# A change to a kernel

A Trainium2 kernel in Tile. Each change is traced through the code before it is run; then its result is given, and at the end why.

## The inputs

From the reference program:

~~~python
D_MODEL = 1024
BATCH = 1
SEQ = 256
DEPTH = 1
CONV_CH = D_MODEL // 2
CONV_K = 31
CONV_GROUPS = 8
POOL_CH = D_MODEL // 2
POOL_WINDOWS = (2, 4, 8, 16)
N_POOL_GROUPS = len(POOL_WINDOWS)
POOL_GROUP_CH = POOL_CH // N_POOL_GROUPS
POOL_GROUP_OUT = D_MODEL // N_POOL_GROUPS
N_BRANCH = 2
COL_A_VAL = CONV_CH
COL_A_GATE = 2 * CONV_CH
COL_POOL = 2 * CONV_CH + POOL_CH
COL_GATE_A = COL_POOL + D_MODEL
IN_COLS = COL_POOL + N_BRANCH * D_MODEL
D_FF = ((8 * D_MODEL // 3 + 127) // 128) * 128
FFN_K = 3
ALPHA = (2.0 * DEPTH) ** 0.25
BETA = (8.0 * DEPTH) ** -0.25
LN_EPS = 1e-5
N_MOD = 6
DEPTH_2 = 2
N_MIXERS = 3
GDN_DK = 128
GDN_DV = 128
GDN_HEADS = D_MODEL // GDN_DK
GDN_CONV = 4
GDN_CHUNK = 64
GDN_QK = GDN_HEADS * GDN_DK
GDN_V = GDN_HEADS * GDN_DV
GDN_IN = 2 * GDN_QK + 2 * GDN_V + 2 * GDN_HEADS
MOBA_DH = 128
MOBA_HEADS = D_MODEL // MOBA_DH
MOBA_BLOCK = 256
MOBA_TOPK = 3
MOBA_QBLOCK = 16
ROPE_THETA = 500000.0
ROPE_DIMS = MOBA_DH // 4
RET_DK = 256
def setup_inputs(seed=0):
    out = dict(first_inputs(seed))
    for name, value in second_inputs(seed + 1).items():
        if name != "x":
            out[name + "_2"] = value
    return out
def setup_inputs(seed=0):
    import zlib
    import numpy as np
    out = dict(_drawn_inputs(seed))
    spreads = {}
    factors = {'b_ada': 8.0,
     'b_dw_a': 8.0,
     'ln_a_g': 8.0,
     'ln_a_b': 49.013,
     'pool_scale': 8.0,
     'b_dw_f': 8.0,
     'a_norm_g_2': 22.712}
    for name, (base, spread) in spreads.items():
        noise = np.random.default_rng([zlib.crc32(name.encode()), seed]).standard_normal(out[name].shape)
        drawn = base * np.exp(spread * noise) if base else spread * noise
        out[name] = jnp.asarray(drawn.astype(out[name].dtype))
    for name, factor in factors.items():
        out[name] = (out[name] * factor).astype(out[name].dtype)
    return out
~~~

## The kernel

This version passes the check below. Parts that the changes do not touch are left out, as marked.

~~~python
from contextlib import ExitStack
import numpy as np
import concourse.bass as bass
import concourse.tile as tile
from concourse import mybir
from concourse._compat import with_exitstack
F32 = mybir.dt.float32
F32R = mybir.dt.float32r
AF = mybir.ActivationFunctionType
OP = mybir.AluOpType
PSUM = bass.MemoryType.PSUM
S = 256
D = 1024
KT = D // 128
CONV_K = 31
POOL_WINDOWS = (2, 4, 8, 16)
ALPHA = 2.0 ** 0.25
ALPHA2 = 4.0 ** 0.25
DFF = 2816
FT = DFF // 128
# ... lines 21 to 24 left out
C_ID, C_U, C_US, C_NM, C_CS = 0, 128, 256, 384, 512
C_PW = C_CS + 512
C_W = C_PW + 3
C_BAND = C_W
C_ALL = C_BAND + 4 * 384
def const_table():
    t = np.zeros((128, C_ALL), np.float32)
    i = np.arange(128)
    t[:, C_ID:C_ID + 128] = np.eye(128)
    t[:, C_U:C_U + 128] = i[:, None] <= i[None, :]
    t[:, C_US:C_US + 128] = i[:, None] > i[None, :]
    t[:, C_NM:C_NM + 128] = np.where(i[None, :] >= i[:, None], 0.0, -BIG)
    p = np.arange(S)
    for g, w in enumerate(POOL_WINDOWS):
        band = (p[:, None] <= p[None, :]) & (p[:, None] > p[None, :] - w)
        band = band / np.minimum(p + 1, w)[None, :] - np.eye(S)
# ... lines 41 to 43 left out
    inv = np.power(np.float32(500000.0), -np.arange(16, dtype=np.float32) / np.float32(16))
    ang = np.arange(S, dtype=np.float32)[None, :] * inv.astype(np.float32)[:, None]
    co, si = np.cos(ang).astype(np.float32), np.sin(ang).astype(np.float32)
    t[0:16, C_CS:C_CS + 256] = co
    t[16:32, C_CS:C_CS + 256] = co
    t[0:16, C_CS + 256:C_CS + 512] = -si
# ... lines 50 to 62 stand in the diff
        self.subs = [Sub(self, i, axis) for i in range(2 if axis else 1)]
        self.loaded = False
class Sub:
    def __init__(self, chunk, i, axis):
        self.chunk, self.i, self.axis = chunk, i, axis
        self.split = self.done = False
class Stream:
    def __init__(self, nc, ctx, tc, chunks, R, H, LA):
        self.nc, self.ch, self.R, self.H, self.LA = nc, chunks, R, H, LA
        self.raw_p = ctx.enter_context(tc.tile_pool(name="raw", bufs=R))
        self.hi_p = ctx.enter_context(tc.tile_pool(name="whi", bufs=H))
        self.lo_p = ctx.enter_context(tc.tile_pool(name="wlo", bufs=H))
        self.subs = [u for c in chunks for u in c.subs]
        self.ssub = [(i, u) for i, u in enumerate(self.subs) if u.chunk.kind == "s"]
        self.raws = [c for c in chunks if c.kind != "d"]
        self.pos = self.nl = self.nr = self.ns = 0
        self.held = [0, 0]
# ... lines 80 to 84 left out
    def _load(self, c):
        if c.kind == "d":
            if c.side is None:
                c.view = self.wd.tile([128, 1024], F32, tag="wd", name="wd", bufs=4)
            else:
                c.view = self.slot(c.side, [128, 1024], F32, "wd")
            self.nc.sync.dma_start(c.view, c.parts[0][1])
        else:
            c.raw = self.raw_p.tile([128, 2048], F32, tag="raw", name="raw")
            c.view = c.raw[:, 0:c.a * c.b].rearrange("p (a b) -> p a b", a=c.a)
            for sl, src in c.parts:
                self.nc.sync.dma_start(c.view if sl is None else c.view[:, :, sl], src)
        c.loaded = True
    def _split(self, u):
        c = u.chunk
        na, nb = c.a, c.b
        raw = c.view
# ... lines 102 to 104 left out
        elif u.axis == "k":
# ... lines 106 to 151 left out
class Side:
    def __init__(self):
        self.tasks = []
    def add(self, gen):
        self.tasks.append([gen, 1])
    def tick(self):
        for t in list(self.tasks):
            t[1] -= 1
            if t[1] <= 0:
                try:
                    t[1] = next(t[0]) or 1
                except StopIteration:
                    self.tasks.remove(t)
# ... lines 165 to 167 left out
class HL:
    def __init__(self, pairs, per):
        self.pairs, self.per = pairs, per
    def _at(self, w, kt, n):
        t = self.pairs[kt // self.per][w]
        i = kt % self.per
        return t[:, i, :] if n == 1 else t[:, i:i + n, :]
    def h(self, kt, n=1):
        return self._at(0, kt, n)
    def l(self, kt, n=1):
        return self._at(1, kt, n)
@with_exitstack
def model_kernel(ctx, tc, a, R=3, H=6, LA=4):
    nc = tc.nc
    v_, s_, g_, t_ = nc.vector, nc.scalar, nc.gpsimd, nc.tensor
# ... lines 183 to 186 left out
    def add(kind, w, r0, nk, c0, n, axis=None):
        chunks.append(Chunk([(None, wsrc(w, r0, nk, c0, n))], nk, n, kind, axis))
    def add_T(w, c0, kind="s"):
        add(kind, w, 0, KT, c0, 256, "n")
    def add_N(w, nchunk, kind="s"):
        for j in range(nchunk):
            add(kind, w, j * 256, 2, 0, D, "k")
    def add_N512(w, c0, c1, kind="f"):
        for kk in range(2):
            chunks.append(Chunk([(slice(0, 256), wsrc(w, kk * 512, 4, c0, 256)),
                                 (slice(256, 512), wsrc(w, kk * 512, 4, c1, 256))] if c1 != c0 + 256 else
                                [(None, wsrc(w, kk * 512, 4, c0, 512))], 4, 512, kind, "k"))
    w_ada, w_in = a["w_ada"][0], a["w_in"][0]
    def ffn_chunks(w13, w2):
        add_N512(w13, 0, DFF)
        for j in range(1, 11):
            add_T(w13, j * 256)
            add_T(w13, DFF + j * 256)
        add_N(w2, 11)
    for j in range(6, 14):
        add_T(w_in, j * 256, "f")
    chunks.append(Chunk([(None, a["w_pool"][0].rearrange("g p n -> p g n"))], 4, 256, "f", "k"))
    for j in range(2):
        add("f", a["w_pw_a"][0], 0, 4, j * 512, 512, "n")
    for j in range(8):
        add("d", a["w_out"][0], j * 128, 1, 0, D)
        chunks[-1].parts = [(None, a["w_out"][0][j * 128:(j + 1) * 128, :])]
        chunks[-1].side = None if j < 4 else j % 2
    ffn_chunks(a["w_up"][0], a["w_down"][0])
# ... lines 216 to 227 stand in the diff
    add_N512(bq, 2 * D, 2 * D + 256)
    for j in range(4):
        add_T(bq, j * 256)
        add_T(bq, D + j * 256)
    add_N512(bq, 2 * D + 512, 2 * D + 768, "s")
    add_N(a["b_w_out_2"][0], 4)
    ffn_chunks(a["f_w13_2"][1], a["f_w2_2"][1])
    const = ctx.enter_context(tc.tile_pool(name="const", bufs=1))
    xp = ctx.enter_context(tc.tile_pool(name="xp", bufs=1))
    gbp = ctx.enter_context(tc.tile_pool(name="gbp", bufs=1))
    hhp = ctx.enter_context(tc.tile_pool(name="hhp", bufs=1))
    sm = ctx.enter_context(tc.tile_pool(name="sm", bufs=4))
    psA = ctx.enter_context(tc.tile_pool(name="psA", bufs=4, space=PSUM))
    psB = ctx.enter_context(tc.tile_pool(name="psB", bufs=4, space=PSUM))
    def bank_a(name="acc"):
        return psA.tile([128, 512], F32, tag="acc", name=name)
    def bank_b(name="pb"):
        return psB.tile([128, 512], F32, tag="pb", name=name)
    ct = const.tile([128, C_W], F32, name="ct")
    cT = const.tile([128, 8], F32, name="cT")
    x = xp.tile([128, 2, D], F32, name="x")
    ident = ct[:, C_ID:C_ID + 128]
    U = ct[:, C_U:C_U + 128]
    US = ct[:, C_US:C_US + 128]
# ... lines 252 to 258 stand in the diff
    b_adaT = cols[:, 0:48]
    b_dwaT = cols[:, 48:52]
    lnagT = cols[:, 52:56]
    lnabT = cols[:, 56:60]
    pscT = cols[:, 60:68]
# ... lines 264 to 270 left out
    side = Side()
    tick = side.tick
    GB = {}
    def load_gb(key, gsrc, bsrc):
        gt = gbp.tile([128, D], F32, tag="g", name="gt")
        bt = gbp.tile([128, D], F32, tag="b", name="bt")
# ... lines 277 to 279 left out
    ROW = {}
    def fold(acc, w, k):
        if k == 0:
            v_.tensor_scalar(acc, w, cT[:, 0:1], None, op0=OP.mult)
        else:
            v_.scalar_tensor_tensor(acc, w, cT[:, k:k + 1], acc, OP.mult, OP.add)
    def ada_cols(acc, n, t, plus):
        pb = bank_b("mod")
# ... lines 288 to 293 left out
    def ada_row_start(m, pool):
        ROW[m] = pool.tile([128, D], F32, tag="row", name="row", bufs=1)
        nc.sync.dma_start(ROW[m], a["b_ada"][0][m * D:(m + 1) * D].partition_broadcast(128))
    def ada_row(acc, m, c0, n):
        pb = bank_b("row")
# ... lines 299 to 304 left out
    def ln_stats(y):
        st = sm.tile([128, 2, 6], F32, tag="st", name="st")
# ... lines 307 to 311 left out
    def h_tiles():
        X = HL([(hhp.tile([128, KT, 256], F32R, tag="hh", name="hh"),
                 hhp.tile([128, KT, 256], F32R, tag="hl", name="hl"))], KT)
        X.f = hhp.tile([128, KT, 256], F32, tag="hf", name="hf")
        return X
    def hl_write(dh, dl, src):
        s_.activation(dh, src, AF.Copy)
        v_.tensor_sub(dl, src, dh.bitcast(F32))
    def to_T(src, half, X, mod=None):
        ts = slice(half * 128, (half + 1) * 128)
        for b in range(2):
            pb = bank_b("tp")
            for i in range(4):
                kt = b * 4 + i
                t_.transpose(pb[:, i * 128:(i + 1) * 128], src[:, kt * 128:(kt + 1) * 128], ident)
            p3 = pb.rearrange("p (k t) -> p k t", k=4)
            if mod is None:
                s_.activation(X.f[:, b * 4:b * 4 + 4, ts], p3, AF.Copy)
                continue
            for i in range(4):
                kt = b * 4 + i
                sc, sh = (modT[:, m + kt:m + kt + 1] for m in mod)
                if b:
                    v_.tensor_scalar(X.f[:, kt, ts], p3[:, i, :], sc, sh, OP.mult, OP.add)
                else:
                    s_.activation(X.f[:, kt, ts], p3[:, i, :], AF.Identity, scale=sc, bias=sh)
    def split_X(X, half):
        ts = slice(half * 128, (half + 1) * 128)
# ... lines 340 to 353 left out
    def pair_T(X, f32=False):
        pb = bank_b()
# ... lines 356 to 365 left out
    def mm_N(out, wh, wl, X, kt, half, first, last):
        ts = slice(half * 128, (half + 1) * 128)
        lh, ll = X.h(kt)[:, ts], X.l(kt)[:, ts]
        t_.matmul(out, lh, wh, start=first, stop=False)
        t_.matmul(out, lh, wl, start=False, stop=False)
        t_.matmul(out, ll, wh, start=False, stop=last)
    def stage_N(X, nk, tail, part1, part2, f32=False, before=None, drain=True, early=None):
        acc = [[bank_a() for _ in range(2)] for _ in range(2)]
# ... lines 374 to 392 left out
        if drain:
            side.drain()
        held = [None] * tail
# ... lines 396 to 428 left out
    def group_N512(X, mid, evict):
        us = []
        accs = [bank_a("n0"), bank_a("n1")]
        for half in range(2):
            ts = slice(half * 128, (half + 1) * 128)
# ... lines 434 to 467 left out
    def res_part1(half, b, acc, gb, alpha, row=None, pool=None):
        xs = x[:, half, :]
        if b == 0:
            RS[half] = sm.tile([128, 2, 6], F32, tag="st", name="st")
        sl = slice(b * 512, (b + 1) * 512)
        src = acc
        if row is not None:
            src = pool.tile([128, 512], F32, tag="gm", name="gm", bufs=2)
            v_.tensor_mul(src, acc, row[:, sl])
        v_.scalar_tensor_tensor(xs[:, sl], xs[:, sl], alpha, src, OP.mult, OP.add)
        v_.bn_stats(RS[half][:, b, :], xs[:, sl])
        if b == 1:
            mv = sm.tile([128, 4], F32, tag="mv", name="mv")
            v_.bn_aggr(mv[:, 0:2], RS[half])
            mean, rstd = rstd_of(mv)
            ln_affine(half, gb, mean, rstd)
    with tc.tile_pool(name="blk1", bufs=1) as b1:
        with tc.tile_pool(name="pro", bufs=1) as pro:
# ... lines 486 to 508 left out
                t = W.raw_p.tile([128, 8, 256], F32, tag="raw", name="adak")
# ... lines 510 to 533 left out
            hF = hhp.tile([128, KT, 256], F32, tag="hf", name="hF")
# ... lines 535 to 546 left out
            st = {}
# ... lines 548 to 636 left out
            def p2(pb):
                return pb.rearrange("p (i t) -> p i t", i=2)
# ... lines 639 to 737 left out
            class MG:
                def __getitem__(self, i):
                    p, k, ts = i
                    return mg[k // 4][p, k % 4, ts]
            X = h_tiles()
# ... lines 743 to 751 left out
            def up2(half):
                side.drain()
                to_T(st[half], half, X, (32, 24))
            mid = stage_N(MG(), 8, 8, up1, up2, f32=True, drain=False, early=EARLY)
# ... lines 756 to 763 left out
        with tc.tile_pool(name="ff", bufs=2) as ff, tc.tile_pool(name="fh", bufs=1) as fp:
# ... lines 765 to 775 left out
            def up_first():
# ... lines 777 to 785 left out
                o0, o1 = otile(0), otile(1)
# ... lines 787 to 789 left out
            def row_gen():
# ... lines 791 to 799 left out
                for j in range(4):
                    ac = b1.tile([128, 512], F32, tag="ada", name="acc", bufs=4)
                    for i in range(2):
                        t = ld.pop(2 * j + i)
                        for k in range(4):
                            kk = i * 4 + k
# ... lines 806 to 833 left out
            X = h_tiles()
            side.add(row)
            mid = stage_N(f, FT, 4, lambda half, b, acc: res_part1(half, b, acc, "ln2", ALPHA, row=ROW[5], pool=b1),
                          lambda half: to_T(x[:, half, :], half, X))
    def ffn(X, mid, gb, last, gkey, gsrc):
        with tc.tile_pool(name="ff2", bufs=2) as ff, tc.tile_pool(name="fh2", bufs=1) as fp:
# ... lines 840 to 846 left out
            def first():
                bk = bank_a("ut")
                for half in range(2):
                    for i in range(2):
                        c0 = i * 256 + half * 128
                        t_.transpose(bk[:, c0:c0 + 128], nt[half][:, i * 128:(i + 1) * 128], ident)
                    if half == 0:
                        yield 2
                hl_write(f.h(0, 2), f.l(0, 2), bk.rearrange("p (i t) -> p i t", i=2))
            group_N512(X, mid, ev)
            load_gb(gb, *gsrc)
            side.add(first())
            for j in range(1, 11):
# ... lines 860 to 864 left out
                hl_write(f.h(2 * j, 2), f.l(2 * j, 2), sg.rearrange("p (i t) -> p i t", i=2))
            out = None if last else h_tiles()
            def p1(half, b, acc):
                res_part1(half, b, acc, gb, ALPHA2)
                if last and b == 1:
                    nc.sync.dma_start(a["out"][0, half * 128:(half + 1) * 128, :], x[:, half, :])
            mid = stage_N(f, FT, 4, p1, (lambda half: None) if last else (lambda half: to_T(x[:, half, :], half, out)))
        return out, mid
    def hv(pb):
        return pb.rearrange("p (h t) -> p h t", h=4)
    fine[0] = True
    with tc.tile_pool(name="gd", bufs=1) as gd:
        dtb = gd.tile([128, 8], F32, name="dtb")
        nc.sync.dma_start(dtb, a["a_dt_bias_2"][0].partition_broadcast(128))
        nal = gd.tile([128, 8], F32, name="nal")
        nc.sync.dma_start(nal, a["a_a_log_2"][0].partition_broadcast(128))
        ngb = gd.tile([128, 128], F32, name="ngb")
        nc.sync.dma_start(ngb, a["a_norm_g_2"][0].partition_broadcast(128))
        zg = gd.tile([128, 2, 8, 128], F32, name="zg")
        def z_group(j, mid):
            def evict(half, p):
                z4 = zg[:, half, j * 4:j * 4 + 4, :]
                s_.activation(z4, hv(p), AF.Silu)
                g_.tensor_tensor(z4, z4, ngb[:, None, :].to_broadcast([128, 4, 128]), OP.mult)
            group_N512(X, mid, evict)
        z_group(0, mid)
        load_gb("l1a", a["ln1_g_2"][0], a["ln1_b_2"][0])
        def small(name):
            return gd.tile([128, 2, 8], F32, name=name)
        beta, e1, xa, nx, e2, den, sv, s2, pl, gg = (small(n) for n in
                                                     ("beta", "e1", "xa", "nx", "e2", "den", "sv", "s2", "pl", "gg"))
# ... lines 896 to 903 stand in the diff
        for k in range(KT):
            o = pba[0:16, 0:256]
            t_.matmul(o, u.wh[:, k, :], X.h(k), start=(k == 0), stop=False)
            t_.matmul(o, u.wh[:, k, :], X.l(k), start=False, stop=False)
            t_.matmul(o, u.wl[:, k, :], X.h(k), start=False, stop=(k == KT - 1))
        W.done(u)
        baT = gd.tile([16, 256], F32, name="baT")
        s_.activation(baT, pba[0:16, 0:256], AF.Copy)
        s_.activation(nal, nal, AF.Exp)
        def gates_gen():
            yield YG1
            pb = bank_b("bat")
            for half in range(2):
                t_.transpose(pb[:, half * 16:half * 16 + 16], baT[:, half * 128:(half + 1) * 128], ident[0:16, 0:16])
            ba = gd.tile([128, 2, 16], F32, name="ba")
            v_.tensor_copy(ba, pb[:, 0:32].rearrange("p (h n) -> p h n", h=2))
            s_.activation(e1, ba[:, :, 0:8], AF.Exp, scale=-1.0)
            v_.tensor_tensor(xa, ba[:, :, 8:16], dtb[:, None, :].to_broadcast([128, 2, 8]), OP.add)
            v_.scalar_tensor_tensor(nx, xa, -1.0, xa, OP.mult, OP.min)
            s_.activation(e2, nx, AF.Exp)
            v_.tensor_scalar(e1, e1, 1.0, None, op0=OP.add)
            v_.reciprocal(beta, e1)
            yield 2
            v_.tensor_scalar(den, e2, 2.0, None, op0=OP.add)
# ... lines 928 to 938 stand in the diff
            pg = bank_b("pg")
            t_.matmul(pg[:, 0:16], U, gg.rearrange("p a b -> p (a b)"), start=True, stop=True)
            t_.matmul(pg[:, 16:24], US, gg[:, 0, :], start=True, stop=True)
            v_.tensor_copy(gc, pg[:, 0:24])
            for q in range(2):
                for half in range(2):
                    yield YG3
                    pb = bank_b("gr")
                    for i in range(4):
                        h = q * 4 + i
                        t_.matmul(pb[:, i * 128:(i + 1) * 128], gg[:, half, h:h + 1].to_broadcast([128, 128]), U,
                                  start=True, stop=True)
# ... lines 951 to 962 stand in the diff
        def conv4(tile0, out):
            pb = pair_T(X)
            ps = [pb[:, i * 256:(i + 1) * 256] for i in range(2)]
            for i in range(2):
                s_.activation(out[:, i, :], ps[i], AF.Copy, scale=aconvT[:, 3, tile0 + i:tile0 + i + 1])
            for sh in (1, 2, 3):
                for i in range(2):
                    t = tile0 + i
                    v_.scalar_tensor_tensor(out[:, i, sh:256], ps[i][:, 0:256 - sh], aconvT[:, 3 - sh, t:t + 1],
                                            out[:, i, sh:256], OP.mult, OP.add)
            s_.activation(out, out, AF.Silu)
        def pair_gen(j, qk):
            sqt = gd.tile([128, 2, 2, 256], F32, tag="sqt", name="sqt", bufs=1)
            for m in range(2):
                s_.activation(sqt[:, m], qk[:, m], AF.Square)
            while not st.get(("E", j // 2)):
                yield 1
            yield YP1
            pss = bank_a("pss")
            for m in range(2):
                for half in range(2):
                    for i in range(2):
                        cc = m * 4 + half * 2 + i
                        t_.matmul(pss[:, cc:cc + 1], sqt[:, m, i, half * 128:(half + 1) * 128], ones[:, 0:1],
                                  start=True, stop=True)
            hs = slice(2 * j, 2 * j + 2)
            v_.tensor_scalar(ssb[:, j, :], pss[:, 0:8], NORM_EPS, None, op0=OP.add)
            s4 = ssb[:, j, :].rearrange("p (a h i) -> p a h i", a=2, h=2)
            rc = sm.tile([128, 2, 2], F32, tag="rc", name="rc")
            v_.reciprocal(rc, s4[:, 1])
            g_.tensor_tensor(rk[:, :, hs], s4[:, 1], phalf[:, None, :].to_broadcast([128, 2, 2]), OP.pow)
            v_.tensor_scalar(rq[:, :, hs], s4[:, 0], 128.0 * NORM_EPS, None, op0=OP.mult)
            v_.tensor_mul(rho[:, :, hs], rc, beta[:, :, hs])
            qT, kT = qk[:, 0], qk[:, 1]
# ... lines 997 to 1060 stand in the diff
                tj = TL[:, :, j:j + 1, 0:w].to_broadcast([128, 2, n, w])
                tv = tmp[:, 0:2 * n * w].rearrange("p (s n w) -> p s n w", s=2, w=w)
# ... lines 1063 to 1079 stand in the diff
                t_.matmul(pb[:, cs[i]], lhs(i), rhs(i), start=True, stop=True)
            return pb
# ... lines 1082 to 1090 stand in the diff
                junk = gd.tile([128, 128], F32, tag="junk", name="junk", bufs=2)
                s_.activation(junk, p[:, cs[i]], AF.Square, accum_out=mss[:, half, q * 4 + i:q * 4 + i + 1])
            m = mss[:, half, q * 4:q * 4 + 4]
            v_.scalar_tensor_tensor(m, m, 1.0 / 128, rq[:, half, q * 4:q * 4 + 4], OP.mult, OP.add)
            g_.tensor_tensor(m, m, mhalf.to_broadcast([128, 4]), OP.pow)
        def scale_o(q, half):
            o = gd.tile([128, 4, 128], F32, tag="og", name="og", bufs=2)
            for i in H4:
                h = q * 4 + i
                v_.scalar_tensor_tensor(o[:, i, :], po[q, half][:, cs[i]], mss[:, half, h:h + 1], zg[:, half, h, :],
                                        OP.mult, OP.mult)
            og[q, half] = o
        def put_o(q, half):
            pb = bank_b("ot")
# ... lines 1105 to 1217 stand in the diff
            for i in range(2):
                for half in range(2):
                    cc = (i * 2 + half) * 128
                    t_.transpose(pb[:, cc:cc + 128], vT[:, i, half * 128:(half + 1) * 128], ident)
            for i in range(2):
                for half in range(2):
                    h = 2 * j + i
# ... lines 1225 to 1241 stand in the diff
        vN = mo.tile([128, 2, 8, 128], F32, name="vN")
        def v_group(j, mid):
            group_N512(X, mid, lambda half, p: s_.activation(vN[:, half, j * 4:j * 4 + 4, :], hv(p), AF.Copy))
        v_group(0, mid)
        load_gb("l1b", a["ln1_g_2"][1], a["ln1_b_2"][1])
        oT = HL([(mo.tile([128, KT, 256], F32R, name="oh"), mo.tile([128, KT, 256], F32R, name="ol"))], KT)
        msk = mo.tile([128, 3, 128], F32, name="msk")
        g_.memset(msk[:, 1, :], 0.0)
        pm = bank_b()
        t_.transpose(pm[:, 0:128], NM, ident)
# ... lines 1252 to 1254 left out
        scale = 128.0 ** -0.5
        cs_b = ct[0:32, None, C_CS:C_CS + 256].to_broadcast([32, 2, 256])
        sn_b = ct[0:32, None, C_CS + 256:C_CS + 512].to_broadcast([32, 2, 256])
        st = {"v": 1}
        def rope(out):
            pb = pair_T(X)
            p3 = pb.rearrange("p (i t) -> p i t", i=2)
            s_.activation(out, p3, AF.Copy)
            t1 = mo.tile([32, 2, 256], F32, tag="t1", name="t1", bufs=2)
# ... lines 1264 to 1267 left out
        def head_gen(h, qT, kT):
            yield 1
            pb = bank_b("sc")
            t_.matmul(pb[:, 0:128], qT[:, 0:128], kT[:, 0:128], start=True, stop=True)
            t_.matmul(pb[:, 128:384], qT[:, 128:256], kT, start=True, stop=True)
            p3 = pb[:, 0:384].rearrange("p (b t) -> p b t", b=3)
            sc = mo.tile([128, 3, 128], F32, tag="sc", name="sc", bufs=4)
# ... lines 1275 to 1278 left out
            v_.tensor_scalar(mx[:, 4:6], mx[:, 0:2], -scale, None, op0=OP.mult)
            s_.activation(sc[:, 0, :], sc[:, 0, :], AF.Exp, scale=scale, bias=mx[:, 4:5], accum_out=mx[:, 6:7])
            s_.activation(sc[:, 1:3, :], sc[:, 1:3, :], AF.Exp, scale=scale, bias=mx[:, 5:6], accum_out=mx[:, 7:8])
            rc = sm.tile([128, 2], F32, tag="rc2", name="rc2")
            v_.reciprocal(rc, mx[:, 6:8])
            v_.tensor_scalar(sc[:, 0, :], sc[:, 0, :], rc[:, 0:1], None, op0=OP.mult)
# ... lines 1285 to 1294 left out
            po = bank_b("po")
# ... lines 1296 to 1299 left out
        for j in range(4):
            qT = mo.tile([128, 2, 256], F32, tag="qT", name="qT", bufs=2)
            kT = mo.tile([128, 2, 256], F32, tag="kT", name="kT", bufs=2)
# ... lines 1303 to 1308 left out
        X = h_tiles()
# ... lines 1310 to 1312 left out
        mid = stage_N(oT, 8, 4, lambda half, b, acc: res_part1(half, b, acc, "l1b", ALPHA2),
# ... lines 1314 to 1337 left out
~~~

## The check

Each version is built for the chip and then run in the instruction-level simulator with its race detector on. The run must end, and the outputs must be finite and agree with the reference within bounds. A version can fail by a data race, a semaphore race, a deadlock, NaN or inf, wrong values, a read of memory that it has not written, or a refusal by the build. The simulator fills memory that was never written with NaN and refuses most reads of bytes that still belong to an earlier tile. Tile gives a tile its slot at its first write; tiles of one tag take their slots in the order in which the code first writes them, while other ready work may be reordered; a deadlock over slots is found when the kernel is built.

## Change 1, to the kernel above

~~~diff
--- before.py
+++ after.py
@@ -50,13 +50,15 @@
     t[16:32, C_CS + 256:C_CS + 512] = si
     t[:, C_PW] = -0.5
     t[:, C_PW + 1] = 0.5
-    t[:, C_PW + 2] = (i % 32) < 16
+    t[:, C_PW + 2] = np.where((i % 32) < 16, 0.0, -1.0)
     return t
 YA, YR, YR2 = 1, 2, 4
 KF, YA2, YC1, YC4, YC2, YC3 = 4, 3, 1, 3, 1, 1
 EARLY = 11
 VAR = 1
-YG1, YG2, YG3, YP1, YP2, YP3, YB, YT, YL, YV = 2, 3, 1, 5, 2, 1, 1, 8, 2, 6
+YG1, YG2, YG3, YP1, YP2, YP3, YV = 2, 3, 1, 5, 2, 1, 6
+YB, YT, YL, YW = (1, 1), (4, 4), (1, 1), (1, 1)
+ORDER = "qqzqqvvvv"
 class Chunk:
     def __init__(self, parts, a, b, kind, axis=None, rows=128):
         self.parts, self.a, self.b, self.kind, self.rows = parts, a, b, kind, rows
@@ -216,12 +218,15 @@
     aw = a["a_w_in_2"][0]
     add_N512(aw, 3 * D, 3 * D + 256)
     add("s", aw, 0, KT, 4096, 16)
-    for j in range(4):
-        add_T(aw, j * 256)
-        add_T(aw, D + j * 256)
-    add_N512(aw, 3 * D + 512, 3 * D + 768, "s")
-    for j in range(4):
-        add_T(aw, 2 * D + j * 256)
+    for n, kind in enumerate(ORDER):
+        j = ORDER[:n].count(kind)
+        if kind == "z":
+            add_N512(aw, 3 * D + 512, 3 * D + 768, "s")
+        elif kind == "v":
+            add_T(aw, 2 * D + j * 256)
+        else:
+            add_T(aw, j * 256)
+            add_T(aw, D + j * 256)
     add_N(a["a_w_out_2"][0], 4)
     ffn_chunks(a["f_w13_2"][0], a["f_w2_2"][0])
     bq = a["b_w_qkv_2"][0]
@@ -252,7 +257,7 @@
     NM = ct[:, C_NM:C_NM + 128]
     mhalf = ct[:, C_PW:C_PW + 1]
     phalf = ct[:, C_PW + 1:C_PW + 2]
-    pm16 = ct[:, C_PW + 2:C_PW + 3]
+    nm16 = ct[:, C_PW + 2:C_PW + 3]
     ones = const.tile([128, 128], F32, name="ones")
     cols = const.tile([128, 3 * 128 + 96], F32, name="cols")
     modT = const.tile([128, 48], F32, name="modT")
@@ -896,8 +901,7 @@
         rk, rq, rho, mss = small("rk"), small("rq"), small("rho"), small("mss")
         gc = gd.tile([128, 24], F32, name="gc")
         ssb = gd.tile([128, 4, 8], F32, name="ssb")
-        L0 = gd.tile([128, 8, 2, 256], F32, name="L0")
-        L1 = gd.tile([128, 8, 2, 128], F32, name="L1")
+        LL = gd.tile([128, 8, 2, 384], F32, name="LL")
         st = {}
         u = W.next()
         pba = bank_b("ba")
@@ -928,11 +932,10 @@
             v_.reciprocal(den, den)
             v_.tensor_mul(sv, e2, den)
             v_.tensor_mul(s2, sv, sv)
-            v_.tensor_scalar(pl, s2, 2.0 / 17, 2.0 / 15, OP.mult, OP.add)
-            for n in (13, 11, 9, 7, 5, 3, 1):
-                v_.tensor_mul(pl, pl, s2)
-                v_.tensor_scalar(pl, pl, 2.0 / n, None, op0=OP.add)
-            v_.tensor_mul(pl, pl, sv)
+            v_.tensor_scalar(pl, s2, 2.0 / 17, None, op0=OP.mult)
+            for n in (15, 13, 11, 9, 7, 5, 3):
+                v_.scalar_tensor_tensor(pl, pl, 2.0 / n, s2, OP.add, OP.mult)
+            v_.scalar_tensor_tensor(pl, pl, 2.0, sv, OP.add, OP.mult)
             v_.scalar_tensor_tensor(pl, xa, 0.0, pl, OP.max, OP.add)
             v_.scalar_tensor_tensor(gg, pl, -1.0, nal[:, None, :].to_broadcast([128, 2, 8]), OP.mult, OP.mult)
             yield YG2
@@ -951,12 +954,12 @@
                     for i in range(4):
                         h = q * 4 + i
                         p = pb[:, i * 128:(i + 1) * 128]
-                        d = L0[:, h, 1, 0:128] if half == 0 else L1[:, h, 1, :]
+                        d = LL[:, h, 1, half * 256:half * 256 + 128]
                         v_.scalar_tensor_tensor(d, p, gc[:, half * 8 + h:half * 8 + h + 1], NM, OP.subtract, OP.add)
                         if half == 1:
-                            s_.activation(L0[:, h, 1, 128:256], p, AF.Exp, bias=gc[:, 16 + h:17 + h])
+                            s_.activation(LL[:, h, 1, 128:256], p, AF.Exp, bias=gc[:, 16 + h:17 + h])
                     hs = slice(q * 4, q * 4 + 4)
-                    d = L0[:, hs, 1, 0:128] if half == 0 else L1[:, hs, 1, :]
+                    d = LL[:, hs, 1, half * 256:half * 256 + 128]
                     s_.activation(d, d, AF.Exp)
                 st["E", q] = True
         side.add(gates_gen())
@@ -997,64 +1000,49 @@
             for i in range(2):
                 yield YP3 if i else YP2
                 h = 2 * j + i
-                pb = bank_a("kk")
-                p0 = pb.rearrange("p (a t) -> p a t", a=2)
-                t_.matmul(p0[:, 0, :], kT[:, i, 0:128], kT[:, i, :], start=True, stop=True)
-                t_.matmul(p0[:, 1, :], kT[:, i, 0:128], qT[:, i, :], start=True, stop=True)
-                pb = bank_a("kk")
-                p1 = pb[:, 0:256].rearrange("p (a t) -> p a t", a=2)
-                t_.matmul(p1[:, 0, :], kT[:, i, 128:256], kT[:, i, 128:256], start=True, stop=True)
-                t_.matmul(p1[:, 1, :], kT[:, i, 128:256], qT[:, i, 128:256], start=True, stop=True)
-                for m in range(2):
-                    v_.scalar_tensor_tensor(L0[:, h, m, :], p0[:, m, :], rho[:, 0, h:h + 1], L0[:, h, 1, :],
-                                            OP.mult, OP.mult)
-                    v_.scalar_tensor_tensor(L1[:, h, m, :], p1[:, m, :], rho[:, 1, h:h + 1], L1[:, h, 1, :],
-                                            OP.mult, OP.mult)
+                for m, rhs in enumerate((kT, qT)):
+                    pb = bank_a("kk")
+                    t_.matmul(pb[:, 0:256], kT[:, i, 0:128], rhs[:, i, :], start=True, stop=True)
+                    t_.matmul(pb[:, 256:384], kT[:, i, 128:256], rhs[:, i, 128:256], start=True, stop=True)
+                    for half, c in enumerate((slice(0, 256), slice(256, 384))):
+                        v_.scalar_tensor_tensor(LL[:, h, m, c], pb[:, c], rho[:, half, h:h + 1], LL[:, h, 1, c],
+                                                OP.mult, OP.mult)
             st["L", j] = True
         RW = 1056
         rr = [gd.tile([128, RW], F32, tag=f"rr{i}", name="rr") for i in range(3)]
         tmp = gd.tile([128, 128], F32, tag="junk", name="tmp", bufs=2)
         wv = gd.tile([128, 2, 8, 128], F32, name="wv")
-        Tmb = gd.tile([128, 16, 128], F32, tag="tm", name="Tm")
-        Ttb = gd.tile([128, 16, 128], F32, tag="tt", name="Tt")
-        Tm = [Tmb[:, 0:8], Tmb[:, 8:16]]
-        Tt = [Ttb[:, 0:8], Ttb[:, 8:16]]
-        LM = [None] * 2
-        Xs = [None] * 2
-        for t in (Tmb, Ttb, *rr):
+        for t in rr:
             g_.memset(t, 0.0)
         g_.memset(rr[2][:, 0:1024:33], 1.0)
         GB4 = [slice(32 * b, 32 * b + 32) for b in range(4)]
+        Tm, Tt, F = {}, {}, []
         def LT(ck, h):
-            return L0[:, h, 0, 0:128] if ck == 0 else L1[:, h, 0, :]
-        def LTs(ck):
-            return L0[:, :, 0, 0:128] if ck == 0 else L1[:, :, 0, :]
-        def base_gen():
+            return LL[:, h, 0, ck * 256:ck * 256 + 128]
+        def base_gen(q):
             G, R, RT = rr
+            hs = slice(4 * q, 4 * q + 4)
             def blk(t):
                 return t[:, 0:1024].rearrange("p (i j) -> p i j", i=32)
             def sub(t):
                 return t.rearrange("p (s r) -> p s r", s=2)[:, :, 0:512].rearrange("p s (i j) -> p s i j", i=16)
             def combo(t, p):
-                return blk(t)[p].rearrange("p i c -> p c i")
-            while not all(st.get(("L", j)) for j in range(4)):
+                return blk(t)[p].rearrange("p i c -> p c i")[:, 0:8, :]
+            while not (st.get(("L", 2 * q)) and st.get(("L", 2 * q + 1)) and (q == 0 or st.get(("T", 0)))):
                 yield 1
+            if q:
+                g_.memset(RT, 0.0)
+                g_.memset(RT[:, 0:1024:33], 1.0)
             for p in GB4:
-                for ck in range(2):
-                    s_.activation(combo(G, p)[:, ck * 8:ck * 8 + 8, :], LTs(ck)[p, :, p], AF.Copy)
-            lm = gd.tile([128, 8, 128], F32, tag="sqt", name="lm0")
-            LM[0] = [lm[:, 0:4], lm[:, 4:8]]
-            LM[1] = [gd.tile([128, 4, 128], F32, tag="og", name="lm1", bufs=2) for _ in range(2)]
-            for t in (lm, *LM[1]):
+                src = LL[p, hs, 0, :].rearrange("p h (s t) -> p s h t", s=3)[:, 0:3:2, :, p]
+                s_.activation(combo(G, p).rearrange("p (c h) i -> p c h i", c=2), src, AF.Copy)
+            Tm[q] = gd.tile([128, 8, 128], F32, tag=f"tm{q}", name="Tm")
+            Tt[q] = gd.tile([128, 8, 128], F32, tag=f"tt{q}", name="Tt")
+            for t in (Tm[q], Tt[q]):
                 g_.memset(t, 0.0)
             v_.transpose(out=blk(R), in_=blk(G))
             RL, TL = sub(R), sub(RT)
             yield 1
-            for ck in range(2):
-                for p in GB4:
-                    for q in range(2):
-                        c1 = slice(p.start + 16, p.stop)
-                        s_.activation(LM[ck][q][p, :, c1], LTs(ck)[p, 4 * q:4 * q + 4, c1], AF.Copy, scale=pm16[p])
             for j in range(15):
                 n, w = 15 - j, j + 1
                 li = RL[:, :, j + 1:16, j:j + 1].to_broadcast([128, 2, n, w])
@@ -1063,17 +1051,22 @@
                 v_.tensor_mul(tv, li, tj)
                 v_.tensor_sub(TL[:, :, j + 1:16, 0:w], TL[:, :, j + 1:16, 0:w], tv)
                 if j % 3 == 2:
-                    yield YB
+                    yield YB[q]
             s_.activation(blk(R), blk(RT).rearrange("p i j -> p j i"), AF.Copy)
             v_.transpose(out=blk(G), in_=blk(RT))
             v_.transpose(out=blk(RT), in_=blk(R))
+            while q and not st.get(("lev", 0)):
+                yield 1
+            if not q:
+                F.append(hhp.tile([128, 2, 8, 128], F32, tag="hf", name="F"))
+                g_.memset(F[0][:, 1], 0.0)
+            s_.activation(F[0][:, 0], ident[:, None, :].to_broadcast([128, 8, 128]), AF.Copy)
             for p in GB4:
-                v_.tensor_copy(Ttb[p, :, p], combo(G, p)[:, 0:16, :])
-                s_.activation(Tmb[p, :, p], combo(RT, p)[:, 0:16, :], AF.Copy)
-            st["T"] = True
+                v_.tensor_copy(Tt[q][p, :, p], combo(G, p))
+                s_.activation(Tm[q][p, :, p], combo(RT, p), AF.Copy)
+            st["T", q] = True
         H4 = range(4)
         cs = [slice(i * 128, (i + 1) * 128) for i in H4]
-        GR = [(ck, q) for q in range(2) for ck in range(2)]
         def mm4(lhs, rhs, pb=None):
             pb = bank_b("m4") if pb is None else pb
             for i in H4:
@@ -1082,9 +1075,8 @@
         def neg(dst, src):
             v_.tensor_scalar(dst, src, -1.0, None, op0=OP.mult)
         po = {}
-        wt = {}
         og = {}
-        oT = []
+        oT = HL([None, None], 4)
         def rms(q, half):
             p = po[q, half]
             for i in H4:
@@ -1105,113 +1097,89 @@
             for i in H4:
                 t_.transpose(pb[:, cs[i]], og[q, half][:, i, :], ident)
             ts = slice(half * 128, (half + 1) * 128)
-            hl_write(oT[0].h(q * 4, 4)[:, :, ts], oT[0].l(q * 4, 4)[:, :, ts], hv(pb))
-        def tail_gen():
-            while not st.get("T"):
+            hl_write(oT.h(q * 4, 4)[:, :, ts], oT.l(q * 4, 4)[:, :, ts], hv(pb))
+        def tail_gen(q):
+            while not st.get(("T", q)):
                 yield 1
-            yield YT
-            X1 = [gd.tile([128, 8, 128], F32, tag=f"rr{ck}", name="X1") for ck in range(2)]
-            for ck, q in GR:
-                hs = slice(q * 4, q * 4 + 4)
-                pb = mm4(lambda i: LM[ck][q][:, i, :], lambda i: Tm[ck][:, q * 4 + i, :])
-                v_.scalar_tensor_tensor(X1[ck][:, hs, :], hv(pb), -1.0, ident[:, None, :].to_broadcast([128, 4, 128]),
-                                        OP.mult, OP.add)
-                if ck:
-                    yield YL
+            yield YT[q]
+            hs = slice(q * 4, q * 4 + 4)
+            X1 = [F[0][:, 0, 4 * ck:4 * ck + 4, :] for ck in range(2)]
+            Xs = [F[0][:, 1, 4 * ck:4 * ck + 4, :] for ck in range(2)]
+            tm = [Tm[q][:, 4 * ck:4 * ck + 4, :] for ck in range(2)]
+            tt = [Tt[q][:, 4 * ck:4 * ck + 4, :] for ck in range(2)]
             for ck in range(2):
-                Xs[ck] = gd.tile([128, 8, 128], F32, tag=("rr2", "sqt")[ck], name="Xs")
-                g_.memset(Xs[ck], 0.0)
-            for ck, q in GR:
-                hs = slice(q * 4, q * 4 + 4)
-                pb = mm4(lambda i: Tt[ck][:, q * 4 + i, :], lambda i: X1[ck][:, q * 4 + i, :])
-                s_.activation(Tm[ck][:, hs, :], hv(pb), AF.Copy)
-                pb = mm4(lambda i: X1[ck][:, q * 4 + i, :], lambda i: Tt[ck][:, q * 4 + i, :])
-                s_.activation(Tt[ck][:, hs, :], hv(pb), AF.Copy)
-                if ck:
-                    yield YL
-            for ck, q in GR:
-                hs = slice(q * 4, q * 4 + 4)
-                pb = mm4(lambda i: LT(ck, q * 4 + i), lambda i: Tm[ck][:, q * 4 + i, :])
+                pb = mm4(lambda i: LT(ck, q * 4 + i), lambda i: tm[ck][:, i, :])
+                for p in GB4:
+                    c = slice(p.start, p.start + 16)
+                    v_.scalar_tensor_tensor(X1[ck][p, :, c], hv(pb)[p, :, c], nm16[p], X1[ck][p, :, c], OP.mult, OP.add)
+            yield YL[q]
+            for ck in range(2):
+                pb = mm4(lambda i: tt[ck][:, i, :], lambda i: X1[ck][:, i, :])
+                pb2 = mm4(lambda i: X1[ck][:, i, :], lambda i: tt[ck][:, i, :])
+                s_.activation(tm[ck], hv(pb), AF.Copy)
+                s_.activation(tt[ck], hv(pb2), AF.Copy)
+            yield YL[q]
+            for ck in range(2):
+                pb = mm4(lambda i: LT(ck, q * 4 + i), lambda i: tm[ck][:, i, :])
                 for o in (0, 64):
-                    s_.activation(Xs[ck][o + 32:o + 64, hs, o:o + 32], hv(pb)[o + 32:o + 64, :, o:o + 32], AF.Copy)
-                if ck:
-                    yield YL
-            for ck, q in GR:
-                hs = slice(q * 4, q * 4 + 4)
-                pb = mm4(lambda i: Tt[ck][:, q * 4 + i, :], lambda i: Xs[ck][:, q * 4 + i, :])
+                    s_.activation(Xs[ck][o + 32:o + 64, :, o:o + 32], hv(pb)[o + 32:o + 64, :, o:o + 32], AF.Copy)
+            yield YL[q]
+            for ck in range(2):
+                pb = mm4(lambda i: tt[ck][:, i, :], lambda i: Xs[ck][:, i, :])
+                s_.activation(tm[ck][32:64, :, 0:32], hv(pb)[32:64, :, 0:32], AF.Copy, scale=-1.0)
+                pb = mm4(lambda i: Xs[ck][:, i, :], lambda i: tt[ck][:, i, :])
                 for o in (0, 64):
-                    neg(Tm[ck][o + 32:o + 64, hs, o:o + 32], hv(pb)[o + 32:o + 64, :, o:o + 32])
-                pb = mm4(lambda i: Xs[ck][:, q * 4 + i, :], lambda i: Tt[ck][:, q * 4 + i, :])
-                for o in (0, 64):
-                    neg(Tt[ck][o:o + 32, hs, o + 32:o + 64], hv(pb)[o:o + 32, :, o + 32:o + 64])
-                if ck:
-                    yield YL
-            for ck, q in GR:
-                hs = slice(q * 4, q * 4 + 4)
+                    neg(tt[ck][o:o + 32, :, o + 32:o + 64], hv(pb)[o:o + 32, :, o + 32:o + 64])
+            yield YL[q]
+            for ck in range(2):
                 pb = bank_b("m4")
                 for i in H4:
-                    t_.matmul(pb[:, i * 128:i * 128 + 64], LT(ck, q * 4 + i)[0:64, :], Tm[ck][0:64, q * 4 + i, 0:64],
+                    t_.matmul(pb[:, i * 128:i * 128 + 64], LT(ck, q * 4 + i)[0:64, :], tm[ck][0:64, i, 0:64],
                               start=True, stop=True)
-                s_.activation(Xs[ck][64:128, hs, 0:64], hv(pb)[64:128, :, 0:64], AF.Copy)
-                if ck:
-                    yield YL
-            for ck, q in GR:
-                hs = slice(q * 4, q * 4 + 4)
+                s_.activation(Xs[ck][64:128, :, 0:64], hv(pb)[64:128, :, 0:64], AF.Copy)
+            yield YL[q]
+            for ck in range(2):
                 pb = bank_b("m4")
                 for i in H4:
-                    t_.matmul(pb[0:64, i * 128:i * 128 + 64], Xs[ck][64:128, q * 4 + i, 0:64],
-                              Tt[ck][64:128, q * 4 + i, 64:128], start=True, stop=True)
-                neg(Tt[ck][0:64, hs, 64:128], hv(pb)[0:64, :, 0:64])
-                if ck:
-                    yield YL
-            while not all(st.get(("v", j)) for j in range(4)):
+                    t_.matmul(pb[0:64, i * 128:i * 128 + 64], Xs[ck][64:128, i, 0:64],
+                              tt[ck][64:128, i, 64:128], start=True, stop=True)
+                neg(tt[ck][0:64, :, 64:128], hv(pb)[0:64, :, 0:64])
+            if not q:
+                g_.memset(F[0][:, 1], 0.0)
+            st["lev", q] = True
+            yield YL[q]
+            while not (st.get(("v", 2 * q)) and st.get(("v", 2 * q + 1))):
                 yield 1
-            wtb = gd.tile([128, 16, 128], F32, tag="tm", name="wt")
-            wt[0], wt[1] = wtb[:, 0:8], wtb[:, 8:16]
-            for q in range(2):
-                hs = slice(q * 4, q * 4 + 4)
-                pb = mm4(lambda i: Tt[0][:, q * 4 + i, :], lambda i: wv[:, 0, q * 4 + i, :])
-                s_.activation(wt[0][:, hs, :], hv(pb), AF.Copy)
-            yield 1
-            for q in range(2):
-                hs = slice(q * 4, q * 4 + 4)
-                pb = mm4(lambda i: L0[:, q * 4 + i, 0, 128:256], lambda i: wt[0][:, q * 4 + i, :])
-                v_.tensor_sub(wv[:, 1, hs, :], wv[:, 1, hs, :], hv(pb))
-                po[q, 0] = mm4(lambda i: L0[:, q * 4 + i, 1, 0:128], lambda i: wt[0][:, q * 4 + i, :], bank_a("o0"))
-                rms(q, 0)
-            yield 1
-            for q in range(2):
-                hs = slice(q * 4, q * 4 + 4)
-                pb = mm4(lambda i: Tt[1][:, q * 4 + i, :], lambda i: wv[:, 1, q * 4 + i, :])
-                s_.activation(wt[1][:, hs, :], hv(pb), AF.Copy)
-                scale_o(q, 0)
-            yield 1
-            oh = gd.tile([128, KT, 256], F32R, tag="tt", name="oh")
-            oT.append(HL([(oh[:, 4 * i:4 * i + 4], gd.tile([128, 4, 256], F32R, tag=f"rr{i}", name="ol")) for i in range(2)], 4))
-            for q in range(2):
-                pb = bank_a("o1")
-                for i in H4:
-                    h = q * 4 + i
-                    t_.matmul(pb[:, cs[i]], L0[:, h, 1, 128:256], wt[0][:, h, :], start=True, stop=False)
-                    t_.matmul(pb[:, cs[i]], L1[:, h, 1, :], wt[1][:, h, :], start=False, stop=True)
-                po[q, 1] = pb
-                rms(q, 1)
-                put_o(q, 0)
-            yield 1
-            for q in range(2):
-                scale_o(q, 1)
-            yield 1
-            for q in range(2):
-                put_o(q, 1)
-                st["o", q] = True
-        for j in range(4):
-            qk = gd.tile([128, 2, 2, 256], F32, tag="qk", name="qk", bufs=2)
-            conv4(2 * j, qk[:, 0])
-            conv4(8 + 2 * j, qk[:, 1])
-            side.add(pair_gen(j, qk))
-        side.add(base_gen())
-        side.add(tail_gen())
-        z_group(1, None)
+            wt = gd.tile([128, 2, 4, 128], F32, tag=f"tm{q}", name="wt")
+            pb = mm4(lambda i: tt[0][:, i, :], lambda i: wv[:, 0, q * 4 + i, :])
+            s_.activation(wt[:, 0], hv(pb), AF.Copy)
+            yield YW[q]
+            pb = mm4(lambda i: LL[:, q * 4 + i, 0, 128:256], lambda i: wt[:, 0, i, :])
+            v_.tensor_sub(wv[:, 1, hs, :], wv[:, 1, hs, :], hv(pb))
+            po[q, 0] = mm4(lambda i: LL[:, q * 4 + i, 1, 0:128], lambda i: wt[:, 0, i, :], bank_a("o0"))
+            rms(q, 0)
+            yield YW[q]
+            pb = mm4(lambda i: tt[1][:, i, :], lambda i: wv[:, 1, q * 4 + i, :])
+            s_.activation(wt[:, 1], hv(pb), AF.Copy)
+            scale_o(q, 0)
+            yield YW[q]
+            pb = bank_a("o1")
+            for i in H4:
+                h = q * 4 + i
+                t_.matmul(pb[:, cs[i]], LL[:, h, 1, 128:256], wt[:, 0, i, :], start=True, stop=False)
+                t_.matmul(pb[:, cs[i]], LL[:, h, 1, 256:384], wt[:, 1, i, :], start=False, stop=True)
+            po[q, 1] = pb
+            rms(q, 1)
+            while not st.get(("T", 1)):
+                yield 1
+            oT.pairs[q] = (gd.tile([128, 4, 256], F32R, tag=f"tt{q}", name="oh"),
+                           gd.tile([128, 4, 256], F32R, tag=f"rr{q}", name="ol"))
+            put_o(q, 0)
+            yield YW[q]
+            scale_o(q, 1)
+            yield YW[q]
+            put_o(q, 1)
+            st["o", q] = True
         def v_gen(j, vT):
             yield YV
             pb = bank_a("vtp")
@@ -1225,17 +1193,34 @@
                     cc = (i * 2 + half) * 128
                     s_.activation(wv[:, half, h, :], pb[:, cc:cc + 128], AF.Copy, scale=rk[:, half, h:h + 1])
             st["v", j] = True
-        for j in range(4):
-            vT = gd.tile([128, 2, 256], F32, tag="qk", name="vT", bufs=2)
-            conv4(16 + 2 * j, vT)
-            side.add(v_gen(j, vT))
-        X = h_tiles()
+        for n, kind in enumerate(ORDER):
+            j = ORDER[:n].count(kind)
+            if kind == "z":
+                z_group(1, None)
+            elif kind == "v":
+                vT = gd.tile([128, 2, 256], F32, tag="vt", name="vT", bufs=3)
+                conv4(16 + 2 * j, vT)
+                side.add(v_gen(j, vT))
+            else:
+                qk = gd.tile([128, 2, 2, 256], F32, tag=("tm0", "tt0", "tm1", "tt1")[j], name="qk")
+                conv4(2 * j, qk[:, 0])
+                conv4(8 + 2 * j, qk[:, 1])
+                side.add(pair_gen(j, qk))
+                if j % 2:
+                    side.add(base_gen(j // 2))
+                    side.add(tail_gen(j // 2))
         def need(q):
             while not st.get(("o", q)):
                 tick()
+        nx = []
+        def p2(half):
+            if not nx:
+                nx.append(h_tiles())
+            to_T(x[:, half, :], half, nx[0])
         need(0)
-        mid = stage_N(oT[0], 8, 4, lambda half, b, acc: res_part1(half, b, acc, "l1a", ALPHA2),
-                      lambda half: to_T(x[:, half, :], half, X), before={4: lambda: need(1)})
+        mid = stage_N(oT, 8, 4, lambda half, b, acc: res_part1(half, b, acc, "l1a", ALPHA2),
+                      p2, before={4: lambda: need(1)})
+        X = nx[0]
     fine[0] = False
     X, mid = ffn(X, mid, "l2a", False, None, (a["ln2_g_2"][0], a["ln2_b_2"][0]))
     with tc.tile_pool(name="mo", bufs=1) as mo:
~~~

### Trace

1. The diff, hunk by hunk.
- Table column `C_PW + 2` becomes 0 / -1 and is renamed `nm16`. The yield constants `YB`, `YT` and `YL` become per-q pairs, and `ORDER` is added.
- Weight chunks are queued in `ORDER`. The consumer loop at the end walks the same string.
- `L0`/`L1` merge into `LL` [128,8,2,384].
- The log1p polynomial is fused.
- The `kk` banks now go per (k,q).
- `base_gen(q)` and `tail_gen(q)` run once per four heads. `Tm`/`Tt` use tags `tm{q}`/`tt{q}`, shared with `qk`, `wt` and `oh`. X1 and Xs live in `F` (tag `hf`). `ol` uses `rr{q}`.
- `vT` gets tag `vt`, bufs 3. `p2` makes `h_tiles()` lazily. `oT` is one HL, filled per q.

2. Polynomial. Does the fused form match? Old: ((2/17·s2+2/15)·s2+2/13)…+2, times sv. New: pl=2/17·s2, then (pl+2/15)·s2, …, (pl+2/3)·s2, then (pl+2)·sv. The values are the same.

3. `LL` layout. Half 0 takes columns 0:256 and half 1 takes 256:384. `d = LL[:, h, 1, half * 256:half * 256 + 128]` gives 0:128 and 256:384, and the cross block 128:256 is written when half is 1. The `kk` bank has 256 + 128 = 384 columns, which is under 512. With m=0 the product reads `LL[:, h, 1, c]` before m=1 overwrites it. Consistent.

4. `ORDER` against the chunk stream: both walk "qqzqqvvvv" with the same j, so no chunk is taken out of turn.

5. `base_gen` indexing. `src` is [32,3,4,128] cut by `0:3:2`, so s is 0 and 2, i.e. columns 0:128 and 256:384, giving [32,2,4,32]. `combo` has 8 slots, c*4+h, as `tm[ck] = Tm[q][:, 4*ck:4*ck+4]` expects. After the block transpose the slot is a partition, so stale slots 8 to 31 cannot mix with slots 0 to 7. For q=1, `RT` is zeroed and its diagonal reset, and G slots 0:8 are rewritten. All of `rr` was memset, so nothing there is unwritten.

6. Does X1 still equal I − L21·T11 without the masked LM? The product with full `LT` is used only at rows of block p, columns p.start to p.start+16. In those columns `Tm` is nonzero only in the first 16 rows of p. Rows with `nm16` = -1 get −L21·T11, and rows with 0 keep the identity. The write in place is elementwise. Equal.

7. Xs. `F[0][:, 1]` is zeroed in `base_gen(0)` and again before `st["lev", 0]`. `base_gen(1)` waits for `lev` before rewriting the identity. Dropping the o=64 update of `tm` loses nothing, because the later read is `tm[ck][0:64, i, 0:64]`.

8. SBUF tags. `tm0`: qk 0, Tm[0], wt; each is 1024 floats. `base_gen(0)` starts after L 0 and L 1, so qk 0 and qk 1 are done. `rr{q}` is reused only after `("T", 1)`. `og` has at most one live tile per q, and bufs is 2. Space shrinks: two 4 KiB `qk` buffers go and three 2 KiB `vt` buffers come.

9. Names. `nx = []` rebinds the tile that `gates_gen` uses, but the pair generators wait on E, which that generator sets far past its use of `nx`, and `need(0)` comes later still. It could matter only if gates had not run after nine groups of ticks. `p2` is also redefined, after its users in blk1.

10. PSUM tag `acc`. `psA` has `bufs=4`. `stage_N` takes `acc = [[bank_a() for _ in range(2)] for _ in range(2)]`, all four. The old tail set `("o", 0)` and `("o", 1)` in one resumption, so `need(0)` finished everything before `stage_N`. Now `need(0)` stops when tail 0 ends. What has tail 1 still to take from `psA`? Its banks are `o0` and `o1`, and `v_gen(3)` takes `vtp`.

11. Count ticks, with n ticks per v group. `v_gen(j)` runs its body 7 ticks after being added (1, then YV=6). Put v1's addition at 0: v1 is done at 7. Tail 0, if its levels are done, then goes wt, o0, wt1/scale, o1 and put, scale, put, about 13. `v_gen(3)` is added at 2n and done at 2n+7, so tail 1 reaches `o1` at 2n+11 or later. That is within 13 only for n ≤ 1.

12. The other gate on tail 1 is T1. `pair_gen(3)` needs 1+5+2+1 ticks, and `base_gen(1)` needs a poll, a yield and five `YB` yields, so T1 is about 16 ticks after qk 3 is added. Tail 1 then waits YT=4, six YL yields and the steps to `o1`: about 30. Tail 0 ends at about max(2n+13, T1+3), on the same origin. For n=1 this is about 19 against 30; for n=4, 21 against 30. For n=9 it is 31, but v3 is added only at 36, so `need(0)` does no tick and `vtp`, `o0` and `o1` are all outstanding. No n leaves tail 1 past `o1` when `need(0)` returns.

13. Then `stage_N` starts. Kt 0 to 3 come from `oT.pairs[0]`, and the four accumulators are opened with those. `side.drain()` at the latest emits tail 1, whose `bank_a("o0")` or `bank_a("o1")` is written after the accumulators in code order. It needs a fifth slot of the tag. An accumulator frees its slot only after its kt 7 product is read by `res_part1`. Kt 4 to 7 read `oT.pairs[1]`, written by `put_o(1, …)` from `og`, which comes from `po[1, …]`, i.e. from the bank that has no slot. The cycle closes. Same-tag order cannot be swapped, so reordering ready work does not open it.

14. What is unseen: lines 374 to 392 and 396 to 428 hold the loop of `stage_N`. The printed `acc`, `drain` and `held = [None] * tail` agree with all four banks being open by then. It would take several ticks before kt 0 to save it. A loop finishing one half first would still need kt 4 to 7, but with only two of the four banks open.

15. Remaining places. The new `F` in tag `hf` follows the old X.f, and `p2` writes the next `hf` after tail 1, in order. `X = nx[0]` needs `p2(0)` called inside `stage_N`; the call is not printed.

16. Forecast. Arithmetic, tags and masks hold. The fault expected is the slot cycle on `psA`: four accumulators wait for heads 4 to 7, whose output banks wait for an accumulator. It should be found when the kernel is built. The doubt lies in the unseen loop of `stage_N` and the tick counts.

Verdict before the run: it deadlocks (chance of passing: 27 in 100).

### Result

The version deadlocked.

~~~text
DeadlockException: Deadlock detected!
Tile vtp_4812 (needed by I-4813, InstMatmult from kernel.py::1189) is waiting for a slot of tag 'acc' of pool 'psA' (bufs=4); all of that tag's slots are held by acc_4751, acc_4752, acc_4753, acc_4754.
Tile raw_4893 (needed by I-4894, InstDMACopy from kernel.py::98) is waiting for a slot of tag 'raw' (without tag= or offset=, a tile's tag is its name) of pool 'raw' (bufs=3); all of that tag's slots are held by raw_4438, raw_4540, raw_4797.
If the tiles on a line above must be live at the same time, raise bufs= for their tag or give some of them another tag.
  line 1319, in kernel: with _tile.TileContext(nc) as tc:
~~~

## Trying a fix

Steps 12 and 13 found this cycle. The message's vtp_4812 waits on tag acc of psA (bufs=4), held by acc_4751 to acc_4754; o0 and o1 of tail 1 would follow. All three banks need psB, which keeps the overlap; raw_4893 likely stalls behind them.

~~~diff
--- before.py
+++ after.py
@@ -1157,5 +1157,5 @@
             pb = mm4(lambda i: LL[:, q * 4 + i, 0, 128:256], lambda i: wt[:, 0, i, :])
             v_.tensor_sub(wv[:, 1, hs, :], wv[:, 1, hs, :], hv(pb))
-            po[q, 0] = mm4(lambda i: LL[:, q * 4 + i, 1, 0:128], lambda i: wt[:, 0, i, :], bank_a("o0"))
+            po[q, 0] = mm4(lambda i: LL[:, q * 4 + i, 1, 0:128], lambda i: wt[:, 0, i, :], bank_b("o0"))
             rms(q, 0)
             yield YW[q]
@@ -1164,5 +1164,5 @@
             scale_o(q, 0)
             yield YW[q]
-            pb = bank_a("o1")
+            pb = bank_b("o1")
             for i in H4:
                 h = q * 4 + i
@@ -1183,5 +1183,5 @@
         def v_gen(j, vT):
             yield YV
-            pb = bank_a("vtp")
+            pb = bank_b("vtp")
             for i in range(2):
                 for half in range(2):
~~~

With the patch no task left after need(0) should take psA, so the four accumulators can wait for heads 4 to 7. The new load is on tag pb: each tail keeps one output bank across yields, and a level step takes two more, so three or four of the four slots are live at worst. A left-out line that holds another pb bank over a tick, or a wrong value behind the deadlock, remains the risk. Chance of passing: 72 in 100.

The patched version passed the check.

The pass confirms that `acc` of `psA` was the tag in short supply and that `psB` has room; the patched version was not run on a chip. It removes the slot cycle, adds no wait on a flag, and keeps the overlap; later `pb` tiles may still have to wait for a slot. "need psB" is too strong for `vtp`: a wait for `("v", 3)` ahead of `stage_N` could also place it. "Steps 12 and 13 found this cycle" credits step 13 too far: it names only `o0` and `o1`.

## Why change 1 failed

Of the `v` flags `tail_gen(0)` waits only for `("v", 0)` and `("v", 1)`, so `need(0)` can return while `v_gen(3)` is still counting down `yield YV`. Its bank is then first written behind the four accumulators. It feeds `wv`, tail 1 waits for `("v", 3)`, and the accumulators need what tail 1 writes into `oT.pairs[1]`.

The deciding rule is the one stated under the check: a tile gets its slot at its first write, and a tag's tiles are first written in code order. Before the change `tail_gen` waited for all four `("v", j)` and set `("o", 0)` and `("o", 1)` in one resumption, so nothing needing `psA` was left.

`pss` and `kk` may stay in `psA`: tail 0 waits for `("T", 1)`, which `base_gen(1)` sets only after `("L", 3)`, so `pair_gen(3)` has ended when `need(0)` returns. With `vtp` moved alone, `o1`, and `o0` if still to come, would probably block next (not run).

On a chip. The build stops while the instructions are being ordered, so no program exists and nothing reaches a chip.

The trace in hindsight. The cycle was right, the blocked tile only partly. Step 10 decided it: it asked what still needed `psA` and listed `vtp`.

Step 13 is incomplete in "emits tail 1, whose `bank_a("o0")` or `bank_a("o1")`": the tile that the build reports is `vtp`, and tail 1 cannot reach its banks before it. Step 16 repeats it in "whose output banks wait for an accumulator".

The figures of steps 11 and 12 show why. From qk 3's addition, v3 is done at 4n+7 and tail 0 ends at about max(2n+13, 19). For n=4 that is 23 against 21, so `vtp` is already outstanding there, not only at n=9.

Step 12 did not know n, tried 1, 4 and 9, and left out the wait for `("lev", 0)`; step 14 rested on left-out lines of `stage_N`. The result settles that all four accumulators were open. The patched version bears out step 10's question: with no `psA` tile left in `v_gen` or the tails, the build goes through.

To carry over. When a combined wait is split so that a consumer holding every slot of a tag starts earlier, list each generator still pending at that point, producers of the later half included, and check which of them takes a tile of that tag.
